# A change to a kernel

A Trainium2 kernel in raw Bass. Each change is traced through the code before it is run; then its result is given, and at the end why.

## The inputs

From the reference program:

~~~python
D_MODEL = 1024
BATCH = 1
SEQ = 256
DEPTH = 1
MEM_LEN = 256
EPS = 1e-5
NEG = -1e30
RET_HEADS = 4
RET_DK = 64
RET_DV = 128
RET_CHUNK = 128
MOBA_HEADS = 8
MOBA_HD = 64
MOBA_BLOCK = 256
MOBA_TOPK = 3
MOBA_QCHUNK = 32
MEM_HEADS = 4
MEM_HD = 128
N_BRANCH = 3
N_EXPERTS = 32
TOP_K = 4
D_FF = D_MODEL
SWIGLU_LIMIT = 7.0
SWIGLU_ALPHA = 1.702
MOE_BLOCK = 256
RET_Q = RET_HEADS * RET_DK
RET_V = RET_HEADS * RET_DV
MOBA_W = MOBA_HEADS * MOBA_HD
MEM_W = MEM_HEADS * MEM_HD
IN_SPLITS = (RET_Q, RET_Q, RET_V, RET_V, MOBA_W, MOBA_W, MOBA_W, MEM_W, N_BRANCH * D_MODEL)
D_IN = sum(IN_SPLITS)
SPLIT_POINTS = tuple(int(v) for v in np.cumsum(IN_SPLITS)[:-1])
kernel_name = "hybrid_retention_moba_memory_moe"
_drawn_inputs = setup_inputs
def setup_inputs(seed: int = 0) -> dict:
    key = jax.random.key(seed)
    ks = jax.random.split(key, 24)
    f32 = jnp.float32
    def nrm(k, shape, fan_in):
        return jax.random.normal(k, shape, f32) * (fan_in ** -0.5)
    def gain(k, shape):
        return 1.0 + 0.02 * jax.random.normal(k, shape, f32)
    L = DEPTH
    return {
        "x": jax.random.normal(ks[0], (BATCH, SEQ, D_MODEL), f32),
        "mem": jax.random.normal(ks[1], (BATCH, MEM_LEN, D_MODEL), f32),
        "g_mix": gain(ks[2], (L, D_MODEL)),
        "w_in": nrm(ks[3], (L, D_MODEL, D_IN), D_MODEL),
        "b_gate": 0.01 * jax.random.normal(ks[4], (L, N_BRANCH * D_MODEL), f32),
        "g_ret_out": gain(ks[5], (L, RET_DV)),
        "g_moba_q": gain(ks[6], (L, MOBA_HD)),
        "g_moba_k": gain(ks[7], (L, MOBA_HD)),
        "g_mem": gain(ks[8], (L, D_MODEL)),
        "w_mem_kv": nrm(ks[9], (L, D_MODEL, 2 * MEM_W), D_MODEL),
        "g_mem_q": gain(ks[10], (L, MEM_HD)),
        "g_mem_k": gain(ks[11], (L, MEM_HD)),
        "w_br_ret": nrm(ks[12], (L, RET_V, D_MODEL), RET_V),
        "w_br_moba": nrm(ks[13], (L, MOBA_W, D_MODEL), MOBA_W),
        "w_br_mem": nrm(ks[14], (L, MEM_W, D_MODEL), MEM_W),
        "w_out": nrm(ks[15], (L, D_MODEL, D_MODEL), D_MODEL),
        "g_ffn": gain(ks[16], (L, D_MODEL)),
        "w_router": nrm(ks[17], (L, D_MODEL, N_EXPERTS), D_MODEL),
        "b_router": 0.01 * jax.random.normal(ks[18], (L, N_EXPERTS), f32),
        "w_mlp1": nrm(ks[19], (L, N_EXPERTS, D_MODEL, 2 * D_FF), D_MODEL),
        "b_mlp1": 0.01 * jax.random.normal(ks[20], (L, N_EXPERTS, 2 * D_FF), f32),
        "w_mlp2": nrm(ks[21], (L, N_EXPERTS, D_FF, D_MODEL), D_FF),
        "b_mlp2": 0.01 * jax.random.normal(ks[22], (L, N_EXPERTS, D_MODEL), f32),
    }
def setup_inputs(seed=0):
    import zlib
    import numpy as np
    out = dict(_drawn_inputs(seed))
    spreads = {}
    factors = {'b_gate': 3.87,
     'g_moba_q': 11.473,
     'g_moba_k': 2.851,
     'g_mem': 4.56,
     'g_mem_q': 2.995,
     'g_mem_k': 2.812,
     'b_mlp1': 21.599,
     'b_mlp2': 24.789,
     'g_ret_out': 5.028,
     'b_router': 3.814,
     'g_ffn': 2.829}
    for name, (base, spread) in spreads.items():
        noise = np.random.default_rng([zlib.crc32(name.encode()), seed]).standard_normal(out[name].shape)
        drawn = base * np.exp(spread * noise) if base else spread * noise
        out[name] = __import__('jax').numpy.asarray(drawn.astype(out[name].dtype))
    for name, factor in factors.items():
        out[name] = (out[name] * factor).astype(out[name].dtype)
    return out
~~~

## The kernel

This version passes the check below. Parts that the changes do not touch are left out, as marked.

~~~python
import concourse.bass as bass
from concourse import mybir
from contextlib import ExitStack
F32 = mybir.dt.float32
F32R = mybir.dt.float32r
I32 = mybir.dt.int32
U32 = mybir.dt.uint32
ALU = mybir.AluOpType
ACT = mybir.ActivationFunctionType
AX = mybir.AxisListType
P = 128
S = 256
TT = S // P
D = 1024
KC = D // P
EPS = 1e-5
RET_H, RET_DK, RET_DV = 4, 64, 128
MOBA_H, MOBA_HD = 8, 64
MEM_H, MEM_HD = 4, 128
NE = 32
TOPK = 4
FF2 = 2 * D
LIMIT, ALPHA = 7.0, 1.702
SL = 64
MISC = 4 * P + 160
MAX_ITEMS = NE + (S * TOPK) // SL
G_COLS = 512
GROUPS = [("rqk", KC), ("mq", KC), ("mk", KC), ("cq", KC), ("ck", KC), ("rv", KC), ("cv", KC), ("mv", KC), ("rg", KC)]
GROUPS += [(f"gate{i}", KC) for i in range(6)]
BRANCH_ORDER = [(n, br) for n in range(2) for br in ("moba", "ret", "mem")]
GROUPS += [(f"br_{br}{n}", 4) for n, br in BRANCH_ORDER]
GROUPS += [(f"out{n}", KC) for n in range(2)]
GI = {name: i for i, (name, _) in enumerate(GROUPS)}
W_IN_COL = {"rqk": 0, "rv": 512, "rg": 1024, "mq": 1536, "mk": 2048, "mv": 2560, "cq": 3072,
            **{f"gate{i}": 3584 + 512 * i for i in range(6)}}
UNITS = [(g, hk) for g, (_, kc) in enumerate(GROUPS) for hk in range(kc // 4)]
N_MIX = len(UNITS)
UNITS_DONE = [sum(1 for (gg, _) in UNITS if gg <= g) for g in range(len(GROUPS))]
MIX_RING = 4
NATIVE_GROUPS = ("rqk",)
PIECES = ((0, 2), (2, 4), (4, 8))
PIECE_AT = [k0 for k0, _ in PIECES]
FIRST_W = (((0, 1, 0), (1, 2, 1)), ((2, 4, 2),), ())
SPLIT_UNITS = [m for m, (g, _) in enumerate(UNITS) if GROUPS[g][0] not in NATIVE_GROUPS]
MIX_HL = 2
SPLIT_3 = SPLIT_UNITS.index(UNITS_DONE[GI["gate5"]])
HI_SLOT = [k % MIX_HL if k < SPLIT_3 else (0, 2, 1)[(k - SPLIT_3) % 3] for k in range(len(SPLIT_UNITS))]
HI_LAST = [max([i for i in range(k) if HI_SLOT[i] == HI_SLOT[k]], default=None) for k in range(len(SPLIT_UNITS))]
assert N_MIX % MIX_RING == 0 and HI_SLOT[SPLIT_3 - 1] == MIX_HL - 1
W1U, W2U = 4, 2
IU = W1U + W2U
LOOPED = NE - 2
LOADS = [("up", 0, u) for u in range(W1U)]
for _j in range(1, LOOPED + 1):
    LOADS += [("up", _j, u) for u in range(W1U)] + [("down", _j - 1, v) for v in range(W2U)]
SLOTS_N = 8
LAST_BANK = {(0, 0): 4, (0, 1): 3, (1, 0): 7, (1, 1): 5}
SLOT = {load: n % SLOTS_N for n, load in enumerate(LOADS)}
USE = {load: n // SLOTS_N for n, load in enumerate(LOADS)}
LAST_DOWN = [(len(LOADS) + v) % SLOTS_N for v in range(W2U)]
assert not set(LAST_DOWN) & {SLOT[load] for load in LOADS[-IU:]}
Q_GROUPS = ["rqk", "mq", "mk", "cq", "ck"]
SCORE_COLS = [slice(0, P), slice(P, 384)]
RQK_BANKS = (0, 1, 4, 5)
HEADS = [("moba", h) for h in range(MOBA_H)] + [("mem", h) for h in range(MEM_H)]
NH = len(HEADS)
SLOTS = ["mv", "rg"] + [f"gate{i}" for i in range(6)]
def out_block(a):
    br, h = HEADS[a]
    return (br, h // 2) if br == "moba" else (br, h)
def schedule():
    def splits(g, which=(0, 1)):
        units = [m for m in SPLIT_UNITS if UNITS[m][0] == g]
        return [("split", m) for i, m in enumerate(units) if i in which]
    def tasks(*keys):
        return [("task",) + key for key in keys]
    tiles = range(TT)
    between = {"rqk": [],
               "mq": [],
               "mk": tasks(*[("qT", "mq", t) for t in tiles], ("ret_s", 0), ("ret_s", 1)),
               "cq": tasks(*[("qT", "mk", t) for t in tiles]),
               "ck": tasks(*[("qT", "cq", t) for t in tiles]),
               "rv": tasks(*[("qT", "ck", t) for t in tiles]),
               "cv": tasks(("ret_o", 0), ("ret_s", 2), ("ret_s", 3))}
    steps = []
    for g in ("rqk", "mq", "mk", "cq", "ck", "rv", "cv"):
        if g == "cv":
            steps += splits(GI[g] + 1, (0,)) + [("group", g)] + between[g] + splits(GI[g] + 1, (1,))
        else:
            steps += splits(GI[g] + 1) + [("group", g)] + between[g]
    for s, g in enumerate(SLOTS):
        last = g == SLOTS[-1]
        steps += splits(GI[g] + 1) + splits(GI[g] + 2) if last else splits(GI[g] + 1, (0,))
        if 0 < s <= NH // 2:
            steps += [("exp", 2 * s - 1), ("sums", 2 * s - 2), ("sums", 2 * s - 1)]
        steps += [("group", g)]
        if g == "mv":
            steps += tasks(("ret_o", 1))
        steps += tasks(*[("pv",) + key for key in dict.fromkeys(out_block(a) for a in (2 * s - 4, 2 * s - 3) if 0 <= a < NH)])
        steps += tasks(*[("pT", a) for a in (2 * s - 2, 2 * s - 1) if 0 <= a < NH])
        if g == "gate4":
            steps += [("silu",)]
        if not last:
            steps += splits(GI[g] + 1, (1,))
        if g == "gate4":
            steps += [("gates", (0, 1, 2))]
        if 2 * s < NH:
            steps += tasks(("sc", 2 * s), ("sc", 2 * s + 1)) + [("exp", 2 * s)]
        if g == "gate5":
            steps += tasks(*[("oT", "ret", t) for t in tiles])
    rest = SPLIT_UNITS[SPLIT_3 + 2:]
    for i, (n, br) in enumerate(BRANCH_ORDER):
        steps += [("split", rest.pop(0)), ("group", f"br_{br}{n}")]
        if i == 4:
            steps += tasks(*[("yT", 0, t) for t in tiles])
    steps += [("group", "out0")] + tasks(*[("yT", 1, t) for t in tiles]) + [("rest", "out0")]
    steps += [("split", rest.pop(0)), ("split", rest.pop(0)), ("half", "out0")]
    steps += [("group", "out1")] + tasks(*[("xT", t, 0) for t in tiles])
    steps += [("half", "out1")] + tasks(*[("xT", t, 1) for t in tiles]) + tasks(("pos",))
    assert not rest and sorted(s[1] for s in steps if s[0] == "split") == SPLIT_UNITS
    return steps
LATE = [("cnt",), ("off",), ("tabT",), ("tab",)] + [("b2", t, n) for t in range(TT) for n in range(2)]
END = IU
LATE_END = 3
LATE_PE = {(0, 0): LATE[1:3], (LATE_END, END): LATE[3:]}
LATE_DVE = {(LATE_END, END): LATE[3:]}
NORMS = ["x", "mem", "mq", "mk", "cq", "ck", "ret0", "ret1", "x2"]
SQUARES = [2, 2, 1, 1, 1, 1, 1, 1, 4]
SUMS = [0, 0, 1, 1, 1, 1, 1, 1, 1]
ROUTE = ["lg0", "lg1", "max0", "max1", "mi0", "mi1", "if", "oh0", "oh1", "m0", "m1", "nv", "rse", "w4", "ow0", "ow1",
         "g0", "g1", "g3", "n", "off", "offr", "s1", "s2", "s3", "t1", "t2", "u1", "u2", "u3", "si", "sz",
         "posi", "gi", "bsel", "it"]
PARTS = [s[1:] for s in schedule() if s[0] == "task" and s[1] in ("pv", "oT", "yT")]
RI = {n: i + 1 for i, n in enumerate(ROUTE)}
STEPS = schedule()
TASKS = {s[1:]: n for n, s in enumerate([s for s in STEPS if s[0] == "task"])}
N_TASKS = len(TASKS)
# ... lines 138 to 167 left out
def build(nc, a, out):
    ctx = ExitStack()
    with ctx:
        def sem(name):
            return ctx.enter_context(nc.semaphore(name))
        def sb(name, shape, dt=F32, scope=ctx):
            return scope.enter_context(nc.sbuf_tensor(name, shape, dt))
# ... lines 175 to 183 left out
        X = sb("X", [P, TT, D])
# ... lines 185 to 189 left out
        mTl = sb("mTl", [P, KC, S], F32R, scope=first)
# ... lines 191 to 193 left out
        mTh = sb("mTh", [P, KC, S], F32R, scope=first)
# ... lines 195 to 197 left out
        ident, before, ones, slotn = (misc[:, i * P:(i + 1) * P] for i in range(4))
# ... lines 199 to 226 left out
        MG = sb("MG", [P, TT, NE])
# ... lines 228 to 230 left out
        PG = sb("PG", [P, 2, TT, MAX_ITEMS])
# ... lines 232 to 243 left out
        V = {g: sb(f"V_{g}", [P, TT, 512], scope=mix) for g in ("rv", "cv", "mv", "rg")}
# ... lines 245 to 248 left out
        PT = [PTs[:, i * 512:(i + 1) * 512] for i in range(4)]
# ... lines 250 to 261 left out
        hTf = PTs[:, :].rearrange("p (k s) -> p k s", s=S)
        y = hx
        xT = hx[:, :, :].rearrange("p t (k s) -> p (t k) s", s=S)
        memT = gates[:, 0, D:3 * D].rearrange("p (k s) -> p k s", s=S)
# ... lines 266 to 274 left out
        XG = sb("XG", [P, KC, SL])
        AT = sb("AT", [P, KC, SL])
        Y = sb("Y", [P, 512])
        R = sb("R", [P, 512])
# ... lines 279 to 281 left out
        SG = sb("SG", [P, TT, SL])
        SS = sb("SS", [P, TT, 2 * SL])
        ST = sb("ST", [P, S])
        BL = sb("BL", [P, 4, SL], F32R)
        ends = sb("b2_and_alibi", [P, 2048 + 1536 - 128 - 4 * 256 + 128])
        SS2 = ends[:, 0:256].rearrange("p (t s) -> p t s", t=TT)
        STL = ends[:, 256:768]
        AT2 = ends[:, 768:1280].rearrange("p (k s) -> p k s", s=SL)
        Y2 = ends[:, 1280:1792]
# ... lines 291 to 293 left out
        PS = ctx.enter_context(nc.psum_tensor("PS", [P, 4096], F32))
        banks = [PS[:, i * 512:(i + 1) * 512] for i in range(8)]
        pair = [PS[:, i * 1024:(i + 1) * 1024].rearrange("p (t n) -> p t n", t=TT) for i in range(2)]
        def bank(key):
            return banks[4 + TASKS[key] % 4]
# ... lines 299 to 303 left out
        memT_in = sem("memT_in")
# ... lines 305 to 327 left out
        wh_done, wl_done = sem("wh_done"), sem("wl_done")
        hTh_done, hTl_done = sem("hTh_done"), sem("hTl_done")
        part_high = sem("part_high")
        bias_in = [sem(f"bias_in{i}") for i in range(2)]
# ... lines 332 to 334 left out
        zeroed = sem("zeroed")
        up_used, down_used = sem("up_used"), sem("down_used")
        sg_done = sem("sg_done")
        ss_mat = sem("ss_mat")
        st_pe, st_act = sem("st_pe"), sem("st_act")
        ga_pe, rows_act, xt_pe, xg = sem("ga_pe"), sem("rows_act"), sem("xt_pe"), sem("xg")
        swi = sem("swi")
        sgm = sem("sgm")
        tr_pe, at = sem("tr_pe"), sem("at")
        yc = sem("yc")
        sc_pe, sc_add = sem("sc_pe"), sem("sc_add")
        last_part = [sem(f"last_part{i}") for i in range(2)]
        end_act, end_dve = sem("end_act"), sem("end_dve")
        out_dma = sem("out_dma")
        N_CONST, N_BCAST = 1, 3
        gains_in, alibi_in = sem("gains_in"), sem("alibi_in")
        def sigmoid_gate(act, i):
            act.wait_ge(pair_sem(f"gate{i}"), GI[f"gate{i}"] // 2 + 1)
            act.activation(gates[:, :, 512 * i:512 * i + 512], gates[:, :, 512 * i:512 * i + 512], ACT.Sigmoid).then_inc(sig_done, 1)
        def mix_high_part(m):
            return mix_hi[HI_SLOT[SPLIT_UNITS.index(m)]]
        def in_sbuf(eng, key):
            n = TASKS[key]
            eng.wait_ge(bank_read[n % 4], n // 4 + 1)
        def late_in_sbuf(eng, key):
            n = LATE.index(key)
            eng.wait_ge(late_read[n % 2], n // 2 + 1)
        def late_bank(key):
            return banks[6 + LATE.index(key) % 2]
        def read_sem(key):
            return bank_read[TASKS[key] % 4]
        def pair_sem(g):
            return pair_free[GI[g] % 2]
        def weight_tile(kind, j, u):
            if isinstance(j, int):
                load = (kind, j, u)
                return ring[SLOT[load]], ring_in[SLOT[load]], 16 * (USE[load] + 1)
            load = (kind, LOOPED if kind == "up" else LOOPED - 1, u)
            return ring[SLOT[load]], ring_in[SLOT[load]], 16 * j + 16 * (USE[load] + 1 - load[1])
        def last_down_tile(v):
            n = len(LOADS) + v
            return ring[LAST_DOWN[v]], ring_in[LAST_DOWN[v]], 16 * (n // SLOTS_N + 1)
        def scatter_bank(t, n):
            return banks[(7, 3, 2, 6)[2 * t + n]]
        def number_of_items(eng):
            late_in_sbuf(eng, ("off",))
            return eng.value_load(items[0:1, MAX_ITEMS:MAX_ITEMS + 1], min_val=0, max_val=MAX_ITEMS - NE - 1) + NE
        def mixer_source(g, hk):
            name = GROUPS[g][0]
            if name in W_IN_COL:
                w, c = a["w_in"][0], W_IN_COL[name]
            elif name in ("ck", "cv"):
                w, c = a["w_mem_kv"][0], 512 * (name == "cv")
            elif name.startswith("br_"):
                w, c = a[{"ret": "w_br_ret", "moba": "w_br_moba", "mem": "w_br_mem"}[name[3:-1]]][0], 512 * int(name[-1])
            else:
                w, c = a["w_out"][0], 512 * int(name[-1])
            return w[512 * hk:512 * hk + 512, c:c + 512].rearrange("(k p) n -> p k n", p=P)
        block = ctx.enter_context(nc.Block())
        @block.sync
        def _(sp):
            for m, (g, hk) in enumerate(UNITS):
# ... lines 397 to 416 left out
                if m == 5:
                    sp.dma_start(memT, a["memT"]).then_inc(memT_in, 16)
            w1, w2 = a["w_mlp1"][0], a["w_mlp2"][0]
            def mixer_left(slot):
# ... lines 421 to 433 left out
            def slot_free(n):
                if n < SLOTS_N:
                    mixer_left(n)
                else:
                    kind, j, u = LOADS[n - SLOTS_N]
                    if kind == "up":
                        sp.wait_ge(up_used, W1U * j + u + 1)
                    else:
                        sp.wait_ge(down_used, W2U * j + u + 1)
            def load_w1(e, u, tile, landed):
                sp.dma_start(tile[:, :], w1[e, 2 * u * P:(2 * u + 2) * P, :].rearrange("e (p k) n -> p (e k n)", k=2)).then_inc(landed, 16)
            def load_w2(e, v, tile, landed):
                sp.dma_start(tile[:, :], w2[e, 4 * v * P:(4 * v + 4) * P, :].rearrange("e (p k) n -> p (e k n)", k=4)).then_inc(landed, 16)
# ... lines 447 to 453 left out
            def expert(j):
                return bass.ds(sp.value_load(items[0:1, bass.ds(j, 1)], min_val=0, max_val=NE - 1), 1)
            def load_item(j):
                e = expert(j)
                for u in range(W1U):
                    sp.wait_ge(up_used, W1U * (j - 1) + u + 1)
                    tile, landed, _ = weight_tile("up", j, u)
                    load_w1(e, u, tile, landed)
                e = expert(j - 1)
                for v in range(W2U):
                    sp.wait_ge(down_used, W2U * (j - 2) + v + 1)
                    tile, landed, _ = weight_tile("down", j - 1, v)
                    load_w2(e, v, tile, landed)
# ... lines 467 to 471 left out
            for v in range(W2U):
                kind, j, u = LOADS[len(LOADS) + v - SLOTS_N]
                sp.wait_ge(*((up_used, W1U * j + u + 1) if kind == "up" else (down_used, W2U * j + u + 1)))
                tile, landed, _ = last_down_tile(v)
                if v < W2U - 1:
                    load_w2(e, v, tile, landed)
                else:
                    for c, n, part_in in ((0, 2, landed), (2, 1, last_part[0]), (3, 1, last_part[1])):
                        rows = w2[e, 4 * v * P:(4 * v + 4) * P, :].rearrange("e (p k) n -> p (e k) n", k=4)
                        sp.dma_start(tile[:, c * D:(c + n) * D].rearrange("p (k n) -> p k n", k=n), rows[:, c:c + n, :]).then_inc(part_in, 16)
            for t in range(TT):
                sp.wait_ge(end_dve, t + 1)
# ... lines 484 to 487 left out
            def load_router(pool):
                pool.dma_start(gffn[:, :], a["g_ffn"][0:1, :].to_broadcast([P, D])).then_inc(bcast_in, 16)
                pool.dma_start(brt[:, :], a["b_router"][0:1, :].to_broadcast([P, NE])).then_inc(bcast_in, 16)
                pool.dma_start(wr[:, :, :], a["w_router"][0].rearrange("(k p) e -> p k e", p=P)).then_inc(bcast_in, 16)
            def normalised(h):
                if HEADS[h][0] == "moba":
                    pool.wait_ge(rcp_done, h + 1)
                else:
                    in_sbuf(pool, ("sc", h))
                for it in range(TT):
                    cols = SCORE_COLS[it] if HEADS[h][0] == "moba" else slice(it * S, (it + 1) * S)
                    ins = pool.tensor_scalar(probs[h % 4][:, cols], probs[h % 4][:, cols], smx[:, 3, 2 * h + it:2 * h + it + 1], None, ALU.mult)
                ins.then_inc(norm_done, 1)
# ... lines 501 to 522 left out
        def _(act):
            def roots(name, count, n):
                i = NORMS.index(name)
                act.wait_ge(sq_done, sum(SQUARES[:i + 1]))
                if SUMS[i]:
                    act.wait_ge(ss_done, sum(SUMS[:i + 1]))
                act.activation(stat[:, 1, 16 * i:16 * i + count], stat[:, 0, 16 * i:16 * i + count], ACT.Sqrt,
                               bias=eps, scale=1.0 / n).then_inc(sd_done, 1)
            def head_roots(name, heads, n):
                i, e = NORMS.index(name), TT * (name == "ck")
                act.wait_ge(sq_done, sum(SQUARES[:i + 1]))
                act.wait_ge(ss_done, sum(SUMS[:i + 1]))
                act.wait_ge(eps2_done, 1 + (name == "ck"))
                for t in range(TT):
                    cols = slice(16 * i + t * heads, 16 * i + (t + 1) * heads)
                    ins = act.activation(stat[:, 1, cols], stat[:, 0, cols], ACT.Sqrt, bias=eps2[:, e + t:e + t + 1], scale=1.0 / n)
                ins.then_inc(sd_done, 1)
            def row_squares(name, src):
                i = NORMS.index(name)
                for t in range(TT):
                    if sum(SQUARES[:i]) + t:
                        act.wait_ge(sq_done, sum(SQUARES[:i]) + t)
                    act.activation(sq, src[:, t, :], ACT.Square,
                                   accum_out=stat[:, 0, 16 * i + t:16 * i + t + 1]).then_inc(sq_done, 1)
                roots(name, TT, D)
            def load_table(func, column):
                act.activation(spare[:, column:column + 1], spare[:, 0:1], func)
            def mix_high(m):
                k = SPLIT_UNITS.index(m)
                act.wait_ge(raw_in[m % MIX_RING], 16 * (m // MIX_RING + (m % MIX_RING >= 2)))
                if HI_LAST[k] is not None:
                    act.wait_ge(unit_used, SPLIT_UNITS[HI_LAST[k]] + 1)
                elif k >= SPLIT_3:
                    act.wait_ge(silu_done, 2)
                    act.wait_ge(task_done, TASKS[("pv",) + out_block(MOBA_H - 1)] + 1)
                act.activation(mix_high_part(m)[:, :], raw[m % MIX_RING][:, :], ACT.Copy).then_inc(wh_done, 1)
            act.wait_ge(warm, 1)
            load_table(ACT.Sqrt, 1)
            act.wait_ge(hTf_done, len(PIECES))
            act.activation(hTh[:, :, :], hTf, ACT.Copy).then_inc(hTh_done, 1)
            for step in STEPS:
                if step[0] == "split":
# ... lines 565 to 592 left out
                elif step[0] == "group":
# ... lines 594 to 600 left out
                    if g == "mk":
                        act.wait_ge(hTf_done, len(PIECES) + 1)
                        act.activation(mTh[:, :, :], hTf, ACT.Copy).then_inc(hTh_done, 1)
                    if g in ("mq", "mk", "cq", "ck"):
                        act.wait_ge(unit_used, UNITS_DONE[GI[g]])
# ... lines 606 to 624 left out
                else:
# ... lines 626 to 633 left out
                    elif kind == "pT":
# ... lines 635 to 637 left out
                        if h >= 4:
                            act.wait_ge(task_done, TASKS[("pv",) + out_block(h - 4)] + 1)
                        act.activation(PT[h % 4][:, 0:n], b[:, 0:n], ACT.Copy).then_inc(read_sem(key), 1)
                    elif kind == "pv":
                        br, c = key[1:]
                        act.wait_ge(task_done, TASKS[key] + 1)
                        act.activation(oTp[br][0][:, c, :], b[:, 0:S], ACT.Copy).then_inc(part_high, 1)
                    elif kind == "oT":
                        br, t = key[1:]
# ... lines 647 to 649 left out
                    elif kind == "yT":
                        n, t = key[1:]
                        act.wait_ge(task_done, TASKS[key] + 1)
                        act.activation(hTh[:, 4 * n:4 * n + 4, t * P:(t + 1) * P], b.rearrange("p (c s) -> p c s", s=P),
                                       ACT.Copy).then_inc(part_high, 1)
                    elif kind == "xT":
                        t, kk = key[1:]
# ... lines 657 to 672 left out
                if step == ("group", "br_moba0"):
                    act.wait_ge(task_done, TASKS[("pv",) + out_block(NH - 1)] + 1)
                    for half in range(2):
                        act.dma_start(b1raw[32 * half:32 * half + 32, :], a["b_mlp1"][0]).then_inc(b1_in, 16)
                if step == ("group", "br_mem1"):
                    load_table(ACT.Sqrt, 1)
                    act.wait_ge(b1_in, 32)
                    act.activation(b1s[0:64, :], b1raw, ACT.Copy).then_inc(b1h, 1)
                for n, t in {("half", "out0"): [(0, 0), (0, 1)], ("group", "out1"): [(1, 0)], ("task", "xT", 0, 1): [(1, 1)]}.get(step, []):
                    act.wait_ge(x2_done, TT * n + t + 1)
# ... lines 683 to 685 left out
            def gathered_rows(i):
                act.wait_ge(ga_pe, i + 1)
                act.activation(R[:, :], banks[3], ACT.Copy).then_inc(rows_act, 1)
            def output_rows(i):
                act.wait_ge(down_used, W2U * (i + 1))
                act.activation(Y[:, :], banks[2], ACT.Copy).then_inc(yc, 1)
            def scatter_matrix(i):
                act.wait_ge(st_pe, i + 1)
                act.activation(ST[:, :], banks[6][:, 0:S], ACT.Copy).then_inc(st_act, 1)
            def activations(j):
                act.wait_ge(tr_pe, j + 1)
                act.activation(AT[:, :, :].rearrange("p (h c) s -> p h c s", h=2),
                               banks[5].rearrange("p (c h s) -> p h c s", h=2, s=SL), ACT.Copy).then_inc(at, 1)
            def body(j):
                later = not isinstance(j, int) or j >= 1
                act.wait_ge(swi, 4 * j + 1)
                act.activation(sig, glu, ACT.Sigmoid, scale=ALPHA).then_inc(sgm, 1)
                gathered_rows(j + 1)
                if later:
                    output_rows(j - 1)
                    scatter_matrix(j - 1)
                activations(j)
# ... lines 708 to 714 left out
            act.wait_ge(swi, 4 * j + 1)
            act.activation(sig, glu, ACT.Sigmoid, scale=ALPHA).then_inc(sgm, 1)
            act.wait_ge(st_pe, j)
            act.activation(STL, banks[6], ACT.Copy).then_inc(st_act, 1)
            act.wait_ge(tr_pe, j + 1)
            act.activation(AT2.rearrange("p (h c) s -> p h c s", h=2),
                           banks[1].rearrange("p (c h s) -> p h c s", h=2, s=SL), ACT.Copy).then_inc(at, 1)
            output_rows(j - 1)
            act.wait_ge(down_used, W2U * (j + 1))
            act.activation(Y2, banks[0], ACT.Copy).then_inc(yc, 1)
            for t in range(TT):
                act.wait_ge(sc_pe, 4 * (j - 1) + 2 * t + 1)
                act.activation(X[:, t, 0:512], banks[LAST_BANK[t, 0]], ACT.Copy).then_inc(end_act, 1)
            for t in range(TT):
                act.wait_ge(end_act, t + 1)
                act.dma_start(out[0, t * P:(t + 1) * P, 0:512], X[:, t, 0:512]).then_inc(out_dma, 16)
        @block.vector
        def _(dve):
            def linked(ins, s, value):
                ins.then_inc(s, 1)
                dve.wait_ge(s, value)
            def reciprocal_roots(name, count):
                i = NORMS.index(name)
                dve.wait_ge(sd_done, i + 1)
                linked(dve.reciprocal(stat[:, 2, 16 * i:16 * i + count], stat[:, 1, 16 * i:16 * i + count]), rs_done, i + 1)
                return stat[:, 2, 16 * i:16 * i + count]
            def row_roots(name):
                i = NORMS.index(name)
                reciprocal_roots(name, TT)
                sd = stat[:, 1, 16 * i:16 * i + TT]
                dve.scalar_tensor_tensor(eps2[:, TT * i:TT * (i + 1)], sd, EPS, sd, ALU.mult, ALU.mult).then_inc(eps2_done, 1)
            def with_gain(src, k0, k1, c):
                dve.tensor_tensor(hTf[:, k0:k1, :], src[:, k0:k1, :],
                                  gcol[:, c + k0:c + k1].rearrange("p (c o) -> p c o", o=1).to_broadcast([P, k1 - k0, S]),
                                  ALU.mult).then_inc(hTf_done, 1)
            rx2 = stat[:, 2, 16 * NORMS.index("x2"):16 * NORMS.index("x2") + TT]
            def gather_matrix(i):
                for t in range(TT):
                    dve.tensor_scalar(SG[:, t, :], slotn[:, 0:SL], posi[:, t, bass.ds(i, 1)], rx2[:, t:t + 1],
                                      ALU.is_equal, ALU.mult).then_inc(sg_done, 1)
                dve.tensor_scalar(BL[0:64, 0:4:3, :], ones[0:64, 0:2 * SL].rearrange("p (a s) -> p a s", a=2), bsel[:, bass.ds(i, 1)],
                                  None, ALU.mult).then_inc(sg_done, 1)
            def token_rows(t, n):
                half = slice(512 * n, 512 * n + 512)
                dve.wait_ge(x2_done, TT * n + t + 1)
                dve.wait_ge(task_done, TASKS[("yT", 1, TT - 1)] + 1)
                dve.tensor_tensor(hx[:, t, half], X[:, t, half], gffn[:, half], ALU.mult).then_inc(xt_done, 1)
            def mix_low(m):
                k = SPLIT_UNITS.index(m)
                dve.wait_ge(wh_done, k + 1)
                dve.tensor_tensor(rest[m % MIX_RING][:, :], raw[m % MIX_RING][:, :], mix_high_part(m)[:, :].bitcast(F32), ALU.subtract)\
                    .then_inc(wl_done, 1)
# ... lines 767 to 769 left out
            for i, (k0, k1) in enumerate(PIECES):
                dve.wait_ge(xT_in[i], 16)
                with_gain(xT, k0, k1, 0)
            dve.wait_ge(hTh_done, 1)
            dve.tensor_tensor(hTl[:, :, :], hTf, hTh[:, :, :].bitcast(F32), ALU.subtract).then_inc(hTl_done, 1)
            for step in STEPS:
                if step[0] == "split":
# ... lines 777 to 780 left out
                if step[0] == "sums":
# ... lines 782 to 784 left out
                    dve.reciprocal(smx[:, 3, cols], smx[:, 2, cols])\
                        .then_inc(rcp_done if HEADS[h][0] == "moba" else read_sem(("sc", h)), 1)
                    continue
                if step[0] == "silu":
# ... lines 789 to 792 left out
                if step[0] in ("group", "half"):
# ... lines 794 to 798 left out
                        dve.wait_ge(const_in, 16 * N_CONST)
                        row_roots("x")
                        dve.tensor_tensor(rx_sq[:, :], rx, rx, ALU.mult).then_inc(rx_sq_done, 1)
                        dve.wait_ge(unit_used, UNITS_DONE[GI[g]])
                        for c in (0, 2):
                            b = RQK_BANKS[c]
                            ins = dve.tensor_copy(qTs[g][:, c:c + 2, :],
                                                  PS[:, 512 * b:512 * b + 1024].rearrange("p (c n) -> p c n", c=2)[:, :, 0:S])
                        ins.then_inc(free, 1)
                    if g == "mq":
                        dve.wait_ge(hTl_done, 1)
                        dve.wait_ge(memT_in, 16)
                        with_gain(memT, 0, KC, KC)
                        row_roots("mem")
                    if g == "mk":
                        dve.wait_ge(hTh_done, 2)
                        dve.tensor_tensor(mTl[:, :, :], hTf, mTh[:, :, :].bitcast(F32), ALU.subtract).then_inc(hTl_done, 1)
                    if g in ("mq", "mk", "cq", "ck"):
                        i, hd = NORMS.index(g), (MOBA_HD if g[0] == "m" else MEM_HD)
                        heads = 512 // hd
                        dve.wait_ge(sq_done, sum(SQUARES[:i + 1]))
                        dve.tensor_reduce(stat[:, 0, 16 * i:16 * i + TT * heads], sq.rearrange("p (g d) -> p g d", d=hd),
                                          AX.X, ALU.add).then_inc(ss_done, 1)
                        r = reciprocal_roots(g, TT * heads)
                        q = Q_GROUPS.index(g)
                        if q >= 3:
                            dve.wait_ge(task_done, TASKS[("qT", Q_GROUPS[q - 2], 1)] + 1)
                        dve.tensor_tensor(tq[q % 2][:, :, :].rearrange("p t (h d) -> p (t h) d", d=hd),
                                          P2.rearrange("p t (h d) -> p (t h) d", d=hd),
                                          r.rearrange("p (g o) -> p g o", o=1).to_broadcast([P, TT * heads, hd]),
                                          ALU.mult).then_inc(free, 1)
                    elif g.startswith("gate"):
                        i = int(g[-1])
                        dve.wait_ge(bias_in[i % 2], 16 * (i // 2 + 1))
                        dve.wait_ge(unit_used, UNITS_DONE[GI[g]])
                        for t in range(TT):
                            ins = dve.scalar_tensor_tensor(gates[:, t, 512 * i:512 * i + 512], P2[:, t, :], rx[:, t:t + 1], bg[:, i % 2, :],
                                                           ALU.mult, ALU.add)
                            if t:
                                ins.then_inc(free, 1)
                    elif g.startswith("br_"):
                        n, br = int(g[-1]), g[3:-1]
                        gate = 2 * {"ret": 0, "moba": 1, "mem": 2}[br] + n
                        col = 512 * gate
                        half = slice(512 * n, 512 * n + 512)
                        dve.wait_ge(unit_used, UNITS_DONE[GI[g]])
                        dve.wait_ge(sig_done, gate + 2)
# ... lines 846 to 882 left out
                elif kind == "ret_s":
                    h = key[1]
                    dve.wait_ge(task_done, TASKS[key] + 1)
                    if h == 0:
                        dve.wait_ge(table_in, 16)
                        dve.wait_ge(hTl_done, 2)
                    if h >= 2:
                        dve.wait_ge(task_done, TASKS[("ret_o", h // 2 - 1)] + 1)
# ... lines 891 to 923 left out
                elif kind == "pv":
                    br, c = key[1:]
                    dve.wait_ge(part_high, PARTS.index(key) + 1)
                    dve.tensor_tensor(oTp[br][1][:, c, :], b[:, 0:S], oTp[br][0][:, c, :].bitcast(F32), ALU.subtract).then_inc(done, 1)
                elif kind in ("oT", "yT"):
                    t = key[2]
# ... lines 930 to 939 left out
                    else:
                        dve.tensor_tensor(low_part, blocks, high_part.bitcast(F32), ALU.subtract).then_inc(done, 1)
                elif kind == "xT":
                    t, kk = key[1:]
# ... lines 944 to 1001 left out
            def scatter_matrix(i, matrix):
                for t in range(TT):
                    dve.tensor_scalar(matrix[:, t, :], slotn, posi[:, t, bass.ds(i, 1)], gi[:, t, bass.ds(i, 1)],
                                      ALU.is_equal, ALU.mult).then_inc(ss_mat, 1)
            def gathered(i):
                dve.wait_ge(xt_pe, i + 1)
                dve.tensor_copy(XG[:, :, :].rearrange("p (h c) s -> p h c s", h=2),
                                banks[4].rearrange("p (c h s) -> p h c s", h=2, s=SL)).then_inc(xg, 1)
            def add(i, q):
                t, n = q // 2, q % 2
                dve.wait_ge(sc_pe, 4 * i + (q + 1))
                dve.tensor_tensor(X[:, t, 512 * n:512 * n + 512], X[:, t, 512 * n:512 * n + 512], scatter_bank(t, n), ALU.add)\
                    .then_inc(sc_add, 1)
            def late_task(key):
# ... lines 1016 to 1026 left out
                elif kind == "off":
# ... lines 1028 to 1039 left out
                    linked(dve.scalar_tensor_tensor(selw[:, 1, NE:], sel[2], 3.0, selw[:, 1, NE:], ALU.mult, ALU.add), rout, RI["u2"])
                    dve.tensor_scalar(selw[:, 1, NE:], selw[:, 1, NE:], -float(SL), None, ALU.mult).then_inc(rout, 1)
                    dve.tensor_copy(selw[:, 0, 0:NE], ident[0:NE, 0:NE]).then_inc(rout, 1)
                    dve.memset(selw[:, 1, 0:NE], 0.0).then_inc(rout, 1)
# ... lines 1044 to 1068 left out
            def gated_unit(j):
                dve.wait_ge(up_used, W1U * (j + 1))
                dve.tensor_scalar(glu, PS[:, 0:1024:2], LIMIT, None, ALU.min).then_inc(swi, 1)
                dve.tensor_scalar(lin, PS[:, 1:1024:2], LIMIT, -LIMIT, ALU.min, ALU.max).then_inc(swi, 1)
                dve.wait_ge(swi, 4 * j + 2)
                dve.scalar_tensor_tensor(lin, lin, 1.0, glu, ALU.add, ALU.mult).then_inc(swi, 1)
                dve.wait_ge(swi, 4 * j + 3)
                dve.wait_ge(sgm, j + 1)
                dve.tensor_tensor(act_t, lin, sig, ALU.mult).then_inc(swi, 1)
# ... lines 1078 to 1085 left out
            with dve.Fori(LATE_END + 1, n_items - 1) as j:
                body(j)
            j = n_items - 1
            for q in range(4):
                add(j - 2, q)
            dve.wait_ge(up_used, W1U * j + 1)
            scatter_matrix(j - 1, SS)
            scatter_matrix(j, SS2)
            gated_unit(j)
            for t in range(TT):
                dve.wait_ge(sc_pe, 4 * (j - 1) + 2 * t + 2)
                dve.tensor_tensor(X[:, t, 512:D], X[:, t, 512:D], banks[LAST_BANK[t, 1]], ALU.add).then_inc(end_dve, 1)
        @block.tensor
        def _(pe):
            def keep_warm(count):
                for _ in range(count):
                    pe.transpose(pair[GI["out1"] % 2][:, 0, 0:P], ident, ident)
            pe.wait_ge(warm, 2)
            for _ in range(8):
                pe.matmul(banks[7][:, 0:P], warm_tile, warm_tile, start=True, stop=True)
            unit = 0
            for step in STEPS:
                if step[0] in ("split", "exp", "sums", "silu", "gates"):
                    continue
                if step[0] in ("group", "half", "rest"):
                    g = step[1]
                    gi_, kc = GI[g], dict(GROUPS)[g]
                    if g == "mq":
                        pe.wait_ge(hTl_done, 1)
                    if g == "ck":
                        pe.wait_ge(hTl_done, 2)
                    if g == "rqk":
                        for k in range(KC):
# ... lines 1119 to 1172 left out
                def transposes(src, blocks=4):
                    for c in range(blocks):
                        mm = pe.transpose(b[:, c * P:(c + 1) * P], src(c), ident)
                    return mm
# ... lines 1177 to 1319 left out
            def gather(i):
                pe.wait_ge(sg_done, 3 * i + 2)
                for t in range(TT):
                    for n in range(2):
                        mm = pe.matmul(banks[3][n * SL:(n + 1) * SL, :], SG[:, t, :], hx[:, t, n * 512:(n + 1) * 512],
                                       start=(t == 0), stop=(t == 1))
                mm.then_inc(ga_pe, 1)
            def token_transposes(i):
                pe.wait_ge(rows_act, i + 1)
                for c in range(4):
                    mm = pe.transpose(banks[4][:, c * P:(c + 1) * P], R[:, 2 * P * (c // 2) + c % 2:2 * P * (c // 2 + 1):2], ident)
                mm.then_inc(xt_pe, 1)
            def biases(i, halves=(0, 1)):
                pe.wait_ge(sg_done, 3 * (i + 1))
                for n in halves:
                    pe.matmul(banks[n], BL[:, 0:2, :].rearrange("p a s -> p (a s)"), b1s[:, n * 512:(n + 1) * 512],
                              start=True, stop=False)
                    pe.matmul(banks[n], BL[:, 2:4, :].rearrange("p a s -> p (a s)"), b1s[:, D + n * 512:D + (n + 1) * 512],
                              start=False, stop=False)
            def up(j, u):
                tile, landed, count = weight_tile("up", j, u)
                pe.wait_ge(landed, count)
                for c in range(2):
                    for n in range(2):
                        for h in range(2):
                            cols = slice(c * FF2 + h * D + n * 512, c * FF2 + h * D + (n + 1) * 512)
                            mm = pe.matmul(PS[h * SL:(h + 1) * SL, n * 512:(n + 1) * 512], XG[:, 2 * u + c, :], tile[:, cols],
                                           start=False, stop=(u == W1U - 1 and c == 1))
                mm.then_inc(up_used, 1)
            def down_products(tile, parts, out, v, c):
                for n in range(2):
                    mm = pe.matmul(out[n * SL:(n + 1) * SL, :], parts[:, 4 * v + c, :],
                                   tile[:, c * D + n * 512:c * D + (n + 1) * 512],
                                   start=(v == 0 and c == 0), stop=(v == W2U - 1 and c == 3))
                return mm
            def down(j, v):
                tile, landed, count = weight_tile("down", j, v)
                pe.wait_ge(landed, count)
                for c in range(4):
                    mm = down_products(tile, AT, banks[2], v, c)
                mm.then_inc(down_used, 1)
            def scatter_transposes(i):
                pe.wait_ge(ss_mat, 2 * (i + 1))
                for t in range(TT):
                    mm = pe.transpose(banks[6][:, t * P:(t + 1) * P], SS[:, t, :], ident)
                mm.then_inc(st_pe, 1)
            def act_transposes(j, out):
                pe.wait_ge(swi, 4 * (j + 1))
                for c in range(4):
                    mm = pe.transpose(out[:, c * P:(c + 1) * P], act_t[:, c:512:4], ident)
                mm.then_inc(tr_pe, 1)
            def scatter(i):
                pe.wait_ge(yc, i + 1)
                pe.wait_ge(st_act, i + 1)
                for t in range(TT):
                    for n in range(2):
                        rows = slice(n * SL, (n + 1) * SL)
                        pe.matmul(scatter_bank(t, n), ST[rows, t * P:(t + 1) * P], Y[rows, :], start=True, stop=True).then_inc(sc_pe, 1)
            def body(j):
                looped = not isinstance(j, int) or j >= 2
# ... lines 1380 to 1423 left out
            for u in range(W1U):
# ... lines 1425 to 1428 left out
                if u in (1, 2):
                    t = u - 1
                    pe.matmul(banks[LAST_BANK[t, 0]], ident, X[:, t, 0:512], start=True, stop=False)
            pe.wait_ge(ss_mat, 2 * (j + 1))
            for i, matrix in enumerate((SS, SS2)):
                for t in range(TT):
                    mm = pe.transpose(banks[6][:, i * S + t * P:i * S + (t + 1) * P], matrix[:, t, :], ident)
            mm.then_inc(st_pe, 1)
            quarters = [(t, n) for t in range(TT) for n in range(2)]
            for v in range(W2U):
                if v == 1:
                    act_transposes(j, banks[1])
                down(j - 1, v)
            pe.wait_ge(at, j + 1)
            for v in range(W2U):
                tile, landed, count = last_down_tile(v)
                if v == 1:
                    pe.wait_ge(yc, j)
                    pe.wait_ge(st_act, j)
                    for t, n in quarters:
                        rows = slice(n * SL, (n + 1) * SL)
                        pe.matmul(banks[LAST_BANK[t, n]], STL[rows, t * P:(t + 1) * P], Y[rows, :], start=(n == 1), stop=False)
                pe.wait_ge(landed, count)
                for c in range(4):
                    if v == W2U - 1 and c >= 2:
                        pe.wait_ge(last_part[c - 2], 16)
                    mm = down_products(tile, AT2, banks[0], v, c)
                mm.then_inc(down_used, 1)
            pe.wait_ge(yc, j + 1)
            for t, n in quarters:
                rows = slice(n * SL, (n + 1) * SL)
                pe.matmul(banks[LAST_BANK[t, n]], STL[rows, S + t * P:S + (t + 1) * P], Y2[rows, :], start=False, stop=True)\
                    .then_inc(sc_pe, 1)
NAMES = ["x", "mem", "g_mix", "w_in", "b_gate", "g_ret_out", "g_moba_q", "g_moba_k", "g_mem", "w_mem_kv", "g_mem_q", "g_mem_k",
         "w_br_ret", "w_br_moba", "w_br_mem", "w_out", "g_ffn", "w_router", "b_router", "w_mlp1", "b_mlp1", "w_mlp2", "b_mlp2"]
def kernel(x, mem, g_mix, w_in, b_gate, g_ret_out, g_moba_q, g_moba_k, g_mem, w_mem_kv, g_mem_q, g_mem_k, w_br_ret, w_br_moba,
           w_br_mem, w_out, g_ffn, w_router, b_router, w_mlp1, b_mlp1, w_mlp2, b_mlp2):
    import numpy as np
    import concourse.bacc as bacc
# ... lines 1468 to 1470 left out
    arrays = {n: np.ascontiguousarray(v) for n, v in given.items()}
    cols = [arrays[n][0].reshape(KC, P).T for n in ("g_mix", "g_mem", "g_ffn")]
    cols += [np.tile(arrays[n][0], P // arrays[n].shape[1])[:, None] for n in ("g_moba_q", "g_moba_k", "g_mem_q", "g_mem_k", "g_ret_out")]
    arrays["gains"] = np.ascontiguousarray(np.concatenate(cols, 1))
# ... lines 1475 to 1480 left out
    aps = {n: nc.dram_tensor(f"in_{n}", v.shape, mybir.dt.from_np(v.dtype), kind="ExternalInput").ap() for n, v in arrays.items()}
    out = nc.dram_tensor("out", (1, S, D), F32, kind="ExternalOutput").ap()
# ... lines 1483 to 1486 left out
~~~

## The check

Each version is built for the chip and then run in the instruction-level simulator with its race detector on. The run must end, and the outputs must be finite and agree with the reference within bounds. A version can fail by a data race, a semaphore race, a deadlock, NaN or inf, wrong values, a read of memory that it has not written, or a refusal by the build. The simulator fills memory that was never written with NaN and refuses most reads of bytes that still belong to an earlier tile.

## Change 1, to the kernel above

~~~diff
--- before.py
+++ after.py
@@ -91,8 +91,6 @@
     for s, g in enumerate(SLOTS):
         last = g == SLOTS[-1]
         steps += splits(GI[g] + 1) + splits(GI[g] + 2) if last else splits(GI[g] + 1, (0,))
-        if 0 < s <= NH // 2:
-            steps += [("exp", 2 * s - 1), ("sums", 2 * s - 2), ("sums", 2 * s - 1)]
         steps += [("group", g)]
         if g == "mv":
             steps += tasks(("ret_o", 1))
@@ -105,7 +103,8 @@
         if g == "gate4":
             steps += [("gates", (0, 1, 2))]
         if 2 * s < NH:
-            steps += tasks(("sc", 2 * s), ("sc", 2 * s + 1)) + [("exp", 2 * s)]
+            steps += tasks(("sc", 2 * s), ("sc", 2 * s + 1))
+            steps += [("exp", 2 * s), ("exp", 2 * s + 1), ("sums", 2 * s), ("sums", 2 * s + 1)]
         if g == "gate5":
             steps += tasks(*[("oT", "ret", t) for t in tiles])
     rest = SPLIT_UNITS[SPLIT_3 + 2:]
@@ -344,6 +343,7 @@
         yc = sem("yc")
         sc_pe, sc_add = sem("sc_pe"), sem("sc_add")
         last_part = [sem(f"last_part{i}") for i in range(2)]
+        y2_right = sem("y2_right")
         end_act, end_dve = sem("end_act"), sem("end_dve")
         out_dma = sem("out_dma")
         N_CONST, N_BCAST = 1, 3
@@ -721,7 +721,7 @@
                            banks[1].rearrange("p (c h s) -> p h c s", h=2, s=SL), ACT.Copy).then_inc(at, 1)
             output_rows(j - 1)
             act.wait_ge(down_used, W2U * (j + 1))
-            act.activation(Y2, banks[0], ACT.Copy).then_inc(yc, 1)
+            act.activation(Y2[:, 0:256], banks[0][:, 0:256], ACT.Copy).then_inc(yc, 1)
             for t in range(TT):
                 act.wait_ge(sc_pe, 4 * (j - 1) + 2 * t + 1)
                 act.activation(X[:, t, 0:512], banks[LAST_BANK[t, 0]], ACT.Copy).then_inc(end_act, 1)
@@ -805,14 +805,11 @@
                             ins = dve.tensor_copy(qTs[g][:, c:c + 2, :],
                                                   PS[:, 512 * b:512 * b + 1024].rearrange("p (c n) -> p c n", c=2)[:, :, 0:S])
                         ins.then_inc(free, 1)
-                    if g == "mq":
+                    if g == "mk":
                         dve.wait_ge(hTl_done, 1)
                         dve.wait_ge(memT_in, 16)
                         with_gain(memT, 0, KC, KC)
                         row_roots("mem")
-                    if g == "mk":
-                        dve.wait_ge(hTh_done, 2)
-                        dve.tensor_tensor(mTl[:, :, :], hTf, mTh[:, :, :].bitcast(F32), ALU.subtract).then_inc(hTl_done, 1)
                     if g in ("mq", "mk", "cq", "ck"):
                         i, hd = NORMS.index(g), (MOBA_HD if g[0] == "m" else MEM_HD)
                         heads = 512 // hd
@@ -827,6 +824,9 @@
                                           P2.rearrange("p t (h d) -> p (t h) d", d=hd),
                                           r.rearrange("p (g o) -> p g o", o=1).to_broadcast([P, TT * heads, hd]),
                                           ALU.mult).then_inc(free, 1)
+                        if g == "mk":
+                            dve.wait_ge(hTh_done, 2)
+                            dve.tensor_tensor(mTl[:, :, :], hTf, mTh[:, :, :].bitcast(F32), ALU.subtract).then_inc(hTl_done, 1)
                     elif g.startswith("gate"):
                         i = int(g[-1])
                         dve.wait_ge(bias_in[i % 2], 16 * (i // 2 + 1))
@@ -1092,6 +1092,8 @@
             scatter_matrix(j - 1, SS)
             scatter_matrix(j, SS2)
             gated_unit(j)
+            dve.wait_ge(down_used, W2U * (j + 1))
+            dve.tensor_copy(Y2[:, 256:512], banks[0][:, 256:512]).then_inc(y2_right, 1)
             for t in range(TT):
                 dve.wait_ge(sc_pe, 4 * (j - 1) + 2 * t + 2)
                 dve.tensor_tensor(X[:, t, 512:D], X[:, t, 512:D], banks[LAST_BANK[t, 1]], ALU.add).then_inc(end_dve, 1)
@@ -1439,22 +1441,26 @@
                 if v == 1:
                     act_transposes(j, banks[1])
                 down(j - 1, v)
+            def scatter_last_but_one(quarters):
+                for t, n in quarters:
+                    rows = slice(n * SL, (n + 1) * SL)
+                    pe.matmul(banks[LAST_BANK[t, n]], STL[rows, t * P:(t + 1) * P], Y[rows, :], start=(n == 1), stop=False)
             pe.wait_ge(at, j + 1)
             for v in range(W2U):
                 tile, landed, count = last_down_tile(v)
-                if v == 1:
+                if v == 0:
                     pe.wait_ge(yc, j)
                     pe.wait_ge(st_act, j)
-                    for t, n in quarters:
-                        rows = slice(n * SL, (n + 1) * SL)
-                        pe.matmul(banks[LAST_BANK[t, n]], STL[rows, t * P:(t + 1) * P], Y[rows, :], start=(n == 1), stop=False)
+                    scatter_last_but_one(quarters[:2])
                 pe.wait_ge(landed, count)
                 for c in range(4):
                     if v == W2U - 1 and c >= 2:
                         pe.wait_ge(last_part[c - 2], 16)
                     mm = down_products(tile, AT2, banks[0], v, c)
                 mm.then_inc(down_used, 1)
+            scatter_last_but_one(quarters[2:])
             pe.wait_ge(yc, j + 1)
+            pe.wait_ge(y2_right, 1)
             for t, n in quarters:
                 rows = slice(n * SL, (n + 1) * SL)
                 pe.matmul(banks[LAST_BANK[t, n]], STL[rows, S + t * P:S + (t + 1) * P], Y2[rows, :], start=False, stop=True)\
~~~

### Trace

1. The hunks, in order.
 - `schedule()`: the `exp`/`sums` steps ahead of each `group` go; both `exp` and both `sums` now follow the two `sc` tasks of the same slot. Touches `probs`, `smx`, `rcp_done`, `bank_read`.
 - New semaphore `y2_right`.
 - ACT tail: `Y2` copied from `banks[0]` for columns 0:256 only, increments `yc`.
 - DVE, group steps: `with_gain(memT, ...)` and `row_roots("mem")` move from `mq` to `mk`. Touches `hTf`, `hTf_done`, `sd_done`, `rs_done`, `eps2_done`, `stat`.
 - DVE: the `mTl` subtraction moves behind the `mk` normalisation; `hTl_done`.
 - DVE tail: waits `down_used`, copies `banks[0][:, 256:512]` to `Y2`, increments `y2_right`.
 - PE tail: the STL products of item j-1 are split, quarters 0 and 1 ahead of v=0, quarters 2 and 3 after the loop; a wait on `y2_right` is added.

2. Schedule hunk: is any task renumbered? `TASKS` counts only `task` steps, and `exp`/`sums` are not tasks, so `bank(key)` and `read_sem(key)` keep their values. Before, slot s issued exp 2s; slot s+1 issued exp 2s+1, sums 2s, sums 2s+1. Now all four sit in slot s. For s=0: exp 0, exp 1, sums 0, sums 1. For s=3: 6, 7. For s=5: 10, 11; s=6 fails `2 * s < NH`. The order among heads is the same 0..11, so counting semaphores keep their order.

3. Can the earlier `exp` of 2s+1 overwrite a live `probs`? Slot 2s+1 mod 4 was last used by head 2s-3, whose `pT` belongs to slot s-1 (2(s-1)-1 = 2s-3). At s=3 that is head 3 with `pT` in slot 2, ahead of `sc` 7. The exp body is in omitted lines, so its exact wait is unseen. Each moved step depends on steps placed before it, so step order gives no cycle here.

4. The `mem` move on DVE. Question: do the fixed counts in `reciprocal_roots` still hold? `linked(ins, s, value)` does `ins.then_inc(s, 1)` and then `dve.wait_ge(s, value)`. `reciprocal_roots(name)` calls it on `rs_done` with value `i + 1`, where `i = NORMS.index(name)` and `NORMS = ["x", "mem", "mq", "mk", ...]`. The values are x 1, mem 2, mq 3, mk 4.
 - Old order: `row_roots("x")` in `rqk` brings 1, wait 1. `row_roots("mem")` in `mq` brings 2, wait 2. Then `reciprocal_roots("mq")` brings 3, wait 3. Every wait matches.
 - New order: x brings 1, wait 1. In group `mq` the `if g == "mk"` branch is skipped, and `r = reciprocal_roots(g, TT * heads)` runs with g = "mq", i = 2. Its reciprocal brings `rs_done` to 2, then DVE waits for 3.

5. Could something else supply the third increment? The next one is `row_roots("mem")`, now in group `mk` and later in the same DVE stream, behind the blocked wait. Printed uses of `rs_done` are only those through `reciprocal_roots`. Some DVE lines are omitted, but an additional increment by this point would have been surplus to the old exact counts 1, 2, 3, each of which guards the value just written. The x, mem and mq calls account for the old 3 completely. DVE stops in group `mq`.

6. Does the stop spread? The multiplication into `tq[0]` that follows carries the `free` increment and never issues. ACT at `mk` waits `hTf_done` for `len(PIECES) + 1` = 4, which `with_gain(memT, ...)` would supply; only 3 have been given. PE at `ck` waits `hTl_done` 2, also behind DVE. Nothing releases DVE.

7. `sd_done`: mq waits 3, and ACT's square roots come in `NORMS` order by their counts, so that wait does not depend on DVE's mem work as far as printed. ACT's place for the mem squares is in omitted lines. If that wait were not met either, the result would still be a stop at this point.

8. `mTl` move: it reads `hTf` and `mTh` after `hTh_done` 2. ACT makes `mTh` in its own `mk` step before the `mk` squares, so it precedes the `sq_done` that DVE awaits. The task `ret_s` 0 waits `hTl_done` 2 and comes after group `mk` on DVE. This part would close.

9. PE tail. Quarters[:2] are banks 4 and 3; [2:] are 7 and 5. Bank 3, `start=True`: its old contents are read by `add(j - 2, q)`, before `gated_unit(j)` on DVE; the `at` wait of j+1 follows `tr_pe`, which follows `swi`, so those adds are done. `STL` and `Y` are covered by the `st_act` and `yc` waits at v=0. The `yc` wait j needs `down_used` 2j, given by `down(j - 1, v)` already. No new cycle.

10. `Y2` halves: ACT and DVE both wait `down_used` `W2U * (j + 1)` and then read `banks[0]`, on all 128 partitions, with nothing between them. The Trainium skill's PSUM page states that ScalarE-read with VectorE-read on one bank and quadrant raises `PSUM_COLLISION`, even at disjoint columns. That is a real hazard, but lies at the end of the kernel.

11. Ranking. The `rs_done` wait for 3 with only 2 increments possible is certain on every schedule and is met in the second group of the mixer. The bank 0 conflict is met only in the last expert item, which is never reached. The forecast is a hang: DVE waits for ever in group `mq`, and PE and ACT stop behind it.

Verdict before the run: it deadlocks (chance of passing: 2 in 100).

### Result

The version deadlocked.

~~~text
DeadlockException: Deadlock detected!
simulate(): machine quiescent with 29 timeline(s) still parked — deadlock:
  core 0 I-1192: parked on SemWait { wait: SyncWait { sync_type: semaphore, id: 143, ant_name: Some("rs_done"), wait_mode: sem_ge_imm, wait_value: Some(3), wait_reg: None }, receive_overhead_ns: 7 }
  core 0 I-2063: parked on SemWait { wait: SyncWait { sync_type: semaphore, id: 136, ant_name: Some("pair_free1"), wait_mode: sem_ge_imm, wait_value: Some(1), wait_reg: None }, receive_overhead_ns: 29 }
[cut]
~~~

## Trying a fix

Step 5 of the trace found this: the park at `rs_done`, `wait_value: Some(3)`, is the `mq` reciprocal, with `row_roots("mem")` queued behind it in `mk`. The cut message also shows `pair_free1` parked at 1. Only `row_roots("mem")` must return ahead of the `mq` reciprocal; `with_gain` may stay in `mk`.

~~~diff
--- before.py
+++ after.py
@@ -806,9 +806,10 @@
                                                   PS[:, 512 * b:512 * b + 1024].rearrange("p (c n) -> p c n", c=2)[:, :, 0:S])
                         ins.then_inc(free, 1)
+                    if g == "mq":
+                        row_roots("mem")
                     if g == "mk":
                         dve.wait_ge(hTl_done, 1)
                         dve.wait_ge(memT_in, 16)
                         with_gain(memT, 0, KC, KC)
-                        row_roots("mem")
                     if g in ("mq", "mk", "cq", "ck"):
                         i, hd = NORMS.index(g), (MOBA_HD if g[0] == "m" else MEM_HD)
~~~

The reciprocals again run in the order x, mem, mq, mk, so `rs_done` matches 1, 2, 3, 4. `row_roots("mem")` needs `sd_done` 2, which the kernel before the change met at this place. `with_gain` still brings `hTf_done` to 4 ahead of the wait for `mTh`. The remaining risks are the moved `exp` steps, whose bodies are left out, and the two engines reading `banks[0]` in the tail, should the check object to that. Chance of passing: 82 in 100.

The patched version failed with a data race.

~~~text
PsumBankConflict: PSUM bank conflict (core 0): Activation READ(PS) and the earlier DVE READ(PS) both use PSUM bank 0, partitions 0-31, and nothing orders them: the earlier instruction is DVE instruction #665 and engine Activation is only synchronized with DVE instructions through #664. Two engines may not access one 2048-byte PSUM bank within the same 32-partition quadrant at the same time, reads included and whether or not their bytes overlap (here partitions 0-127 on DVE and 0-127 on Activation): the bank is one single-ported RAM per partition and the hardware does not arbitrate. On trn2 the NEFF runs to completion and NRT reports TRAINIUM_NC_ERROR_TYPE_PSUM_COLLISION (NRT_EXEC_COMPLETED_WITH_ERR, code 1004), a colliding read can return corrupted data and a colliding Activation or DVE write is mostly dropped; measured for every pairing of a PE write, an Activation read or write and a DVE read or write in one block, clean across quadrants and across banks. Order the two with a semaphore wait, or put them on different banks. (neuron-cc's scheduler fences such pairs, in a pass concour
~~~

### A second try, on top of the first

The first fault is gone: the run now passes `rs_done` and reaches the tail, where a fault that it hid shows, the one named in step 10 of the trace. The message, cut at its end, names an Activation READ and an earlier DVE READ of bank 0. ACT reads `banks[0][:, 0:256]` and DVE reads `banks[0][:, 256:512]`, each after only `down_used` at `W2U * (j + 1)`. Disjoint columns do not separate them, since the bank and the partitions are the same. The change's split of the `Y2` copy set it off. The repair must order the reads while both engines keep their halves. ACT's copy already raises `yc` to `j + 1`, `output_rows(j - 1)` having brought `j`, so a DVE wait for that count suffices and needs no new semaphore.

~~~diff
--- before.py
+++ after.py
@@ -1095,4 +1095,5 @@
             gated_unit(j)
             dve.wait_ge(down_used, W2U * (j + 1))
+            dve.wait_ge(yc, j + 1)
             dve.tensor_copy(Y2[:, 256:512], banks[0][:, 256:512]).then_inc(y2_right, 1)
             for t in range(TT):
~~~

DVE now reads bank 0 only after ACT's half is complete. ACT's path to `yc` at `j + 1` needs nothing that DVE does after this wait, so no cycle arises, and no later increment of `yc` exists. PE still waits for both halves before its last products. ACT's following reads use banks 4 and 7, clear of bank 0. The main risk is another fault hidden behind this one, which nothing printed suggests. Chance of passing: 92 in 100.

The patched version passed the check.

The run confirms that both patches together cure the hang and the conflict; the patched version was not run on a chip. The new wait adds no more order than two readers of one bank need, but it gives up the overlap of the two `Y2` copies. Letting ACT wait for `y2_right` would order them equally well. The early `exp`/`sums` steps and the split of the STL products passed with the rest, and no run tested them alone.

## Why change 1 failed

Two rules decide the case. Each call of `reciprocal_roots` adds one and waits for its place in `NORMS`, so the calls must follow that order; the first kernel kept it by calling `row_roots("mem")` before the `mq` roots. Two engines may not read one PSUM bank and quadrant unordered; there, ACT alone copied `Y2`. A chip would hang on the first: the Trainium skill's page on debugging hangs names unsatisfiable semaphore waits as a cause (not run).

The trace in hindsight. The forecast of a deadlock was right, by the right cause: step 4 counted two increments against a wait for 3, and step 5 placed the missing one behind it.

One statement is false. Step 6 says "The multiplication into `tq[0]`". `Q_GROUPS.index("mq")` is 1, so the target is `tq[1]`; the hang is unaffected.

Step 3 rested partly on the left-out exp body, and step 7 on left-out ACT lines. The runs confirm that the first stop is on `rs_done`. The patched version keeps the early `exp`/`sums` steps and the split of the STL products, and the check accepts both as part of the whole.

Step 10's conflict on bank 0 was not reached in the first run. It was reached once the hang was mended, and failed the second run. The trace had therefore found both faults, and ranked them in the order in which they appear. On a chip the Trainium skill's PSUM page makes such a pair of reads an error (not run).

To carry over. When a call that increments a counting semaphore and waits for a value fixed by its place in a list is moved, recount the increments in the new issue order, including calls that the move now lets run earlier. When a copy out of one PSUM bank is split over two engines, order the parts that share a 32-partition quadrant: disjoint columns of the bank do not separate them, while different banks or different quadrants do.
